# A change to a kernel

A Trainium2 kernel in Tile. Each change is traced through the code before it is run; then its result is given, and at the end why.

## The inputs

From the reference program:

~~~python
D_MODEL = 1024
BATCH = 1
SEQ = 512
DEPTH = 2
GRID_W = 64
CTX_LEN = 256
HEAD_DIM = 64
N_HEADS = D_MODEL // HEAD_DIM
HEADS_A = N_HEADS // 2
HEADS_B = N_HEADS - HEADS_A
GQA_GROUP = 4
KV_A = HEADS_A // GQA_GROUP
KV_B = HEADS_B // GQA_GROUP
WINDOW = 128
Q_BLOCK = 128
HEADS_C = D_MODEL // (2 * HEAD_DIM)
FFN_HIDDEN = ((8 * D_MODEL // 3 + 255) // 256) * 256
ROPE_THETA = 10000.0
EPS = 1e-6
NEG_INF = -1e30
N_EVEN = (DEPTH + 1) // 2
N_ODD = DEPTH // 2
EVEN_IN = (HEADS_A + 2 * KV_A + HEADS_B + 2 * KV_B) * HEAD_DIM
EVEN_OUT = (HEADS_A + HEADS_B) * HEAD_DIM
ODD_IN = 3 * 2 * HEADS_C * HEAD_DIM
ODD_OUT = HEADS_C * 2 * HEAD_DIM
kernel_name = "hybrid_dit_window_axial_diff_prefix"
_drawn_inputs = setup_inputs
def setup_inputs(seed: int = 0) -> dict:
    key = jax.random.key(seed)
    ks = jax.random.split(key, 26)
    f32 = jnp.float32
    def nrm(k, shape, s):
        return jax.random.normal(k, shape, f32) * s
    def gain(k, shape):
        return 1.0 + 0.02 * jax.random.normal(k, shape, f32)
    D, F, d = D_MODEL, FFN_HIDDEN, HEAD_DIM
    return {
        "x": nrm(ks[0], (BATCH, SEQ, D), 1.0),
        "c": nrm(ks[1], (BATCH, D), 1.0),
        "ctx": nrm(ks[2], (BATCH, CTX_LEN, D), 1.0),
        "c_ctx": nrm(ks[3], (D,), 1.0),
        "mod_w": nrm(ks[4], (DEPTH, D, 6 * D), 0.5 * D ** -0.5),
        "mod_b": nrm(ks[5], (DEPTH, 6 * D), 0.02),
        "norm_mix_w": gain(ks[6], (DEPTH, D)),
        "norm_ffn_w": gain(ks[7], (DEPTH, D)),
        "ev_w_in": nrm(ks[8], (N_EVEN, D, EVEN_IN), D ** -0.5),
        "ev_w_out": nrm(ks[9], (N_EVEN, EVEN_OUT, D), EVEN_OUT ** -0.5),
        "ev_qn_a": gain(ks[10], (N_EVEN, d)),
        "ev_kn_a": gain(ks[11], (N_EVEN, d)),
        "ev_qn_b": gain(ks[12], (N_EVEN, d)),
        "ev_kn_b": gain(ks[13], (N_EVEN, d)),
        "ev_sink_a": nrm(ks[14], (N_EVEN, HEADS_A), 0.5),
        "od_w_in": nrm(ks[15], (N_ODD, D, ODD_IN), D ** -0.5),
        "od_w_out": nrm(ks[16], (N_ODD, ODD_OUT, D), ODD_OUT ** -0.5),
        "od_qn": gain(ks[17], (N_ODD, d)),
        "od_kn": gain(ks[18], (N_ODD, d)),
        "od_lq1": nrm(ks[19], (N_ODD, d), 0.1),
        "od_lk1": nrm(ks[20], (N_ODD, d), 0.1),
        "od_lq2": nrm(ks[21], (N_ODD, d), 0.1),
        "od_lk2": nrm(ks[22], (N_ODD, d), 0.1),
        "od_subln": gain(ks[23], (N_ODD, 2 * d)),
        "ffn_w_in": nrm(ks[24], (DEPTH, D, 2 * F), D ** -0.5),
        "ffn_w_out": nrm(ks[25], (DEPTH, F, D), F ** -0.5),
    }
def setup_inputs(seed=0):
    import zlib
    import numpy as np
    out = dict(_drawn_inputs(seed))
    spreads = {}
    factors = {'norm_mix_w': 8.0,
     'norm_ffn_w': 6.625,
     'ev_qn_a': 8.0,
     'ev_kn_a': 8.0,
     'ev_qn_b': 8.0,
     'ev_kn_b': 8.0,
     'ev_sink_a': 8.0,
     'od_qn': 8.0,
     'od_kn': 8.0,
     'od_lq1': 8.0,
     'od_lk1': 8.0,
     'od_lq2': 37.516,
     'od_lk2': 8.0,
     'od_subln': 197.35}
    for name, (base, spread) in spreads.items():
        noise = np.random.default_rng([zlib.crc32(name.encode()), seed]).standard_normal(out[name].shape)
        drawn = base * np.exp(spread * noise) if base else spread * noise
        out[name] = __import__('jax').numpy.asarray(drawn.astype(out[name].dtype))
    for name, factor in factors.items():
        out[name] = (out[name] * factor).astype(out[name].dtype)
    return out
~~~

## The kernel

This version passes the check below. Parts that the changes do not touch are left out, as marked.

~~~python
import math
from contextlib import ExitStack
import numpy as np
import concourse.bass as bass
import concourse.tile as tile
from concourse import mybir
from concourse._compat import with_exitstack
F32 = mybir.dt.float32
F32R = mybir.dt.float32r
BF16 = mybir.dt.bfloat16
AF = mybir.ActivationFunctionType
ALU = mybir.AluOpType
AX = mybir.AxisListType
AP = bass.AP
P = 128
D = 1024
KT = D // P
SEQ = 512
CTX = 256
NT = (SEQ + CTX) // P
NTX = SEQ // P
TOK = SEQ + CTX
HD = 64
FFN = 2816
NF = FFN // P
EPS = 1e-6
NEG = -1e30
GRID_W = 64
THETA = 10000.0
CTX_FIRST = (4, 5, 0, 1, 2, 3)
# ... lines 31 to 37 stand in the diff
C_N = C_S4 + 4
def swap_pairs(ap):
    dims = [list(d) for d in ap.ap]
    step, n = dims[-1]
    return AP(ap.tensor, ap.offset + step, dims[:-1] + [[2 * step, n // 2], [-step, 2]])
# ... lines 43 to 48 left out
def backbone(es: ExitStack, tc: tile.TileContext, x, c, ctx, c_ctx, mod_w, mod_b, norm_mix_w, norm_ffn_w,
# ... lines 50 to 53 left out
    PSUM = bass.MemoryType.PSUM
    cp = es.enter_context(tc.tile_pool(name="cp", bufs=1))
    keep = es.enter_context(tc.tile_pool(name="keep", bufs=1))
    small = es.enter_context(tc.tile_pool(name="small", bufs=6))
    dram = es.enter_context(tc.tile_pool(name="dram", bufs=1, space=bass.MemoryType.DRAM))
    p_1 = es.enter_context(tc.tile_pool(name="p_1", bufs=1, space=PSUM))
    def score_banks():
        return tc.tile_pool(name="p_sc", bufs=2, space=PSUM, reuse_waits="tile")
    def block_banks():
        return tc.tile_pool(name="p_fb", bufs=2, space=PSUM, reuse_waits="tile")
    sc_pool = score_banks()
    p_sc = sc_pool.__enter__()
    turn = {"acc": 0, "tr": 0, "sum": 0}
    marks = {}
    def mark(ins):
        marks[ins.ins.engine] = ins.ins
        return ins
    def behind_marks():
        stack = ExitStack()
        for ins in marks.values():
            stack.enter_context(tc.issue_after(ins))
        return stack
    def phase_pool(name, side="left"):
        return tc.tile_pool(name=name, bufs=1, side=side, reuse_waits="tile")
    class Pool:
        def __init__(self, name, side="left"):
            self.cm = phase_pool(name, side)
            self.pool = self.cm.__enter__()
        def close(self):
            self.cm.__exit__(None, None, None)
    def raw_tile(shape, name):
        return keep.tile(shape, F32, name=name, tag="raw", bufs=2)
    def acc_tile(name, n=512, one=None):
        if one is None:
            one = turn["acc"] = 1 - turn["acc"]
        return p_1.tile([P, 512], F32, name=name, tag=f"acc{one}")[:, :n]
    def tr_tile(name, shape, dt=F32, one=None):
        if one is None:
            one = turn["tr"] = 1 - turn["tr"]
        return p_1.tile(shape, dt, name=name, tag=f"tr{one}")
# ... lines 94 to 98 left out
    rows = start.pool.tile([48, P], F32, name="rows")
    nc.scalar.dma_start(rows[0:8, :], c.rearrange("o (k p) -> (o k) p", p=P))
    nc.scalar.dma_start(rows[8:16, :], c_ctx.rearrange("(k p) -> k p", p=P))
    nc.scalar.dma_start(rows[16:32, :], norm_mix_w.rearrange("l (k p) -> (l k) p", p=P))
    nc.scalar.dma_start(rows[32:48, :], norm_ffn_w.rearrange("l (k p) -> (l k) p", p=P))
# ... lines 104 to 116 left out
    nc.scalar.activation(rows[0:16, :], rows[0:16, :], AF.Silu)
    pcol = tr_tile("pcol", [P, 48])
    nc.tensor.transpose(pcol, rows, ident[0:48, 0:48])
    cols = cp.tile([P, 48], F32, name="cols")
    nc.vector.tensor_copy(cols, pcol)
# ... lines 122 to 127 left out
    nc.vector.tensor_copy(s_pad[:, :, 0:2], cols[:, 0:16].rearrange("p (i k) -> p k i", i=2))
    sel2 = cst[:, C_S2:C_S2 + 2]
    def rsqrt(ss, n, inv, tag):
        r = small.tile([P, n], F32, name="rs_" + tag, tag="rs_" + tag)
        nc.gpsimd.tensor_scalar(r, ss, inv, EPS, ALU.mult, ALU.add)
        nc.gpsimd.tensor_tensor(r, r, neghalf[:, :n], ALU.pow)
# ... lines 134 to 144 stand in the diff
            w = new_tile([P, kp, width], "modw")
# ... lines 146 to 157 stand in the diff
        for b in range(nb):
            nc.tensor.transpose(pt[:, b, :], r[:, b * P:(b + 1) * P], ident)
        sums = small.tile([P, nb, 2], F32, name="modsum", tag="modsum", bufs=2)
        nc.vector.tensor_reduce(sums, pt.rearrange("p b (j c) -> p b c j", j=4)[:, :, 0:2, :], AX.X, ALU.add)
        add_mod(l, part, k0, k1, sums, 2)
    def mod_chunks_by_pool(chunks, pool):
        width = 256
        all_accs = []
        for l, part, n, streams in chunks:
            c0 = part * D + n * width
            accs = [pool.tile([P, width], F32, name="ma", tag="ma", bufs=4) for _ in range(streams)]
            for pc in range(2):
                w = pool.tile([P, 4, width], F32, name="modw", tag="mw", bufs=2)
                nc.sync.dma_start(
                    w, mod_w[l, pc * 4 * P:(pc + 1) * 4 * P, c0:c0 + width].rearrange("(j p) n -> p j n", p=P))
                for i, acc in reversed(list(enumerate(accs))):
                    pr = pool.tile([P, 4, width], F32, name="modp", tag="mp", bufs=1) if i else w
                    for k in range(4):
                        kk = 8 * i + 4 * pc + k
                        if i:
                            nc.gpsimd.tensor_scalar(pr[:, k], w[:, k], cols[:, kk:kk + 1], 1.0, ALU.mult, ALU.mult)
                        else:
                            nc.scalar.activation(pr[:, k], w[:, k], AF.Copy, scale=cols[:, kk:kk + 1])
                    nc.gpsimd.tensor_add(pr[:, 0:2], pr[:, 0:2], pr[:, 2:4])
                    if pc == 0:
                        nc.gpsimd.tensor_add(acc, pr[:, 0], pr[:, 1])
                    else:
# ... lines 185 to 190 stand in the diff
                             tile_position=(0, 32 * j))
# ... lines 192 to 197 stand in the diff
                             start=True, stop=True)
        i = 0
        for l, part, n, streams in chunks:
            add_mod(l, part, 2 * n, 2 * n + 2, ps[:, :, i:i + streams], streams)
            i += streams
    def add_mod(l, part, k0, k1, ps, streams):
        mc = modc[l][:, part, k0:k1, 0:streams]
        nc.vector.tensor_tensor(mc, ps, bc(bcol[:, l, part, k0:k1], 2, streams), ALU.add)
        if part in (1, 4):
            f = 0 if part == 1 else 1
            w0 = 16 + 16 * f + 8 * l
            nc.vector.scalar_tensor_tensor(aff[l][:, f, k0:k1, 0:streams], mc, 1.0,
                                           bc(cols[:, w0 + k0:w0 + k1], 2, streams), ALU.add, ALU.mult)
    def gate_row(l, part, i, pool, bank=None):
        ps = tr_tile("gps", [KT, P])
        nc.tensor.transpose(ps, modc[l][:, part, :, i], ident)
        row = small.tile([KT, P], F32, name="grow", tag="grow", bufs=2)
        nc.vector.tensor_copy(row, ps)
        mem = dram.tile([KT, P], F32, name="gmem", tag="gmem", bufs=2)
        nc.sync.dma_start(mem, row)
        g = pool.tile([P, D], F32, name=f"g{i}", tag=f"g{i}")
        nc.sync.dma_start(g, dram_rows(mem.rearrange("k p -> (k p)")))
        return g
    hT = [[keep.tile([P, KT, SEQ], F32R, name=f"hT{j}", tag=f"hT{j}"), None] for j in range(2)]
    def ctx_room(shape, dtype, name):
        return [keep.tile(shape, dtype, name=f"{name}{j}", tag=f"hTc{j}") for j in range(2)]
    def open_ctx():
        for j, new in enumerate(ctx_room([P, KT, TOK - SEQ], F32R, "hTc")):
            hT[j][1] = new
    open_ctx()
    def cols_T(j, s0, s1):
        return hT[j][0][:, :, s0:s1] if s1 <= SEQ else hT[j][1][:, :, s0 - SEQ:s1 - SEQ]
    def tile_T(j, t):
        return cols_T(j, t * P, (t + 1) * P)
    def norm_steps(t, xt, l, f, pool, tags=(("nh", 2), ("nhc", 2)), room=None):
        i = 0 if t < NTX else 1
        h, hc = room or (pool.tile([P, KT, P], F32, name=name, tag=tag, bufs=n)
# ... lines 235 to 238 left out
        r = rsqrt(ss, 1, 1.0 / D, "n")
        nc.gpsimd.tensor_scalar(h, xt, r, 1.0, ALU.mult, ALU.mult)
        yield
# ... lines 242 to 257 left out
        for _ in norm_steps(*args, **kw):
# ... lines 259 to 262 left out
        for c0 in range(0, n, m):
            c = (*[slice(None)] * (len(raw.shape) - 1), slice(c0, c0 + m))
            nc.gpsimd.tensor_sub(lo[c], raw[c], hi[c])
    def unit(pool, views, shape, bufs, name, sub=None, new_tile=raw_tile):
        raw = new_tile(shape, name + "r")
# ... lines 268 to 278 left out
    def load_x(t, back=False):
# ... lines 280 to 335 left out
    def rotate(raw, nq, nk, t, w, tb, pool):
# ... lines 337 to 344 left out
        parts = [p for p in ((0, 0, nq), (1, nq, nk)) if p[2]]
# ... lines 346 to 365 left out
    def residual(xt, ps, g, n, pool=None, eng=nc.vector, rb=2):
# ... lines 367 to 375 left out
    def weights0(b, wp, sub, new_tile=raw_tile):
        qc, kc, vc = ((b * 256, 512 + 64 * b, 640 + 64 * b) if b < 2 else
                      (768 + (b - 2) * 256, 1280 + 64 * (b - 2), 1408 + 64 * (b - 2)))
        ws = []
# ... lines 380 to 388 left out
    def in_proj0(b, ws, tabs, wp, st, qp):
# ... lines 390 to 393 left out
        late = None
        yield qs, kT, vv
        for t in CTX_FIRST:
# ... lines 397 to 412 left out
            def late(t=t, qd=qd, kd=kd):
# ... lines 414 to 426 left out
    def attend0(b, t, state, o_t, sink, negsink, mp):
# ... lines 428 to 447 left out
        for hp in range(2):
# ... lines 449 to 451 left out
            for hh in range(2):
                sc = p_sc.tile([P, 1024], F32, name="sc", tag="sc")
# ... lines 454 to 489 left out
        wide = mp.tile([P, 2, P], F32, name="wide", tag="wide")
# ... lines 491 to 520 left out
    def in_proj1(h, tabs, wp, st, wh, qp):
        wc, tb = tabs
        ws = []
# ... lines 524 to 533 left out
        late = None
        yield qs, kT, vv
        for t in CTX_FIRST:
# ... lines 537 to 557 left out
            def late(t=t, nq=nq, qd=qd if nq else None, kd=kd):
# ... lines 559 to 575 left out
    def attend1(h, t, state, o_t, nlam, subln, mp):
# ... lines 577 to 580 left out
        for a in range(2):
            sc = p_sc.tile([P, 1024], F32, name="sc", tag="sc")
# ... lines 583 to 618 left out
    def out_units(new_block, new_down, w_out):
        for k in range(KT):
            raw = raw_tile([P, D], "wor")
            nc.sync.dma_start(raw, w_out[0, k * P:(k + 1) * P, :])
            if k < KT // 2:
                u = []
                for c in range(2):
                    part = raw[:, c * 512:(c + 1) * 512]
# ... lines 627 to 636 left out
    class OutProj:
        def __init__(self, l, units, o_t, xs):
            self.l, self.units, self.ws, self.o_t, self.xs, self.g = l, units, [], o_t, xs, {}
        def gates(self, streams, pool, bank=None):
# ... lines 641 to 663 left out
        def some(self, ps, t, n, ks, first, last):
            ohi, olo = tile_T(0, t), tile_T(1, t)
            for k in ks:
                w = self.ws[k]
# ... lines 668 to 670 left out
                self.at = nc.tensor.matmul(ps, olo[:, k, :], a, start=False, stop=k == last)
        def begin(self, t, n, bank, ks=range(KT)):
            ps = acc_tile("ops", one=bank)
            self.some(ps, t, n, ks, ks[0], None)
            return ps
        def end(self, ps, t, n, ks, pool=None, add=nc.vector):
            self.some(ps, t, n, ks, None, ks[-1])
            residual(self.xs[t], ps, self.g[0 if t < NTX else 1], n, pool, add, 1)
        def sum(self, t, n, bank=None, pool=None, add=nc.vector, ks=range(KT)):
            ps = acc_tile("ops", one=bank)
            self.some(ps, t, n, ks, ks[0], ks[-1])
            residual(self.xs[t], ps, self.g[0 if t < NTX else 1], n, pool, add, 1)
        def sums(self, t, bank=None, pool=None, add=nc.vector, order=(range(KT), range(KT))):
            for n in range(2):
                self.sum(t, n, bank, pool, add, order[n])
        def last_sums(self, t):
            ohi, olo = tile_T(0, t), tile_T(1, t)
            ps = p_sc.tile([P, 1024], F32, name="ops", tag="sc")
            for k in range(KT):
                for x, j, q in ((ohi, 0, 0), (ohi, 1, 1), (olo, 0, 2)):
                    for n in range(2):
                        c = slice(n * 512, (n + 1) * 512)
                        nc.tensor.matmul(ps[:, c], x[:, k, :], self.ws[k][n][j],
                                         start=k == 0 and q == 0, stop=k == KT - 1 and q == 2)
            for n in range(2):
                residual(self.xs[t], ps[:, n * 512:(n + 1) * 512], self.g[0 if t < NTX else 1], n)
    chain = {}
    class Pinned:
        def __init__(self, eng):
            self.eng = eng
        def __getattr__(self, name):
            op = getattr(self.eng, name)
            def issue(*args, **kw):
                with tc.issue_after(chain[self.eng]) if self.eng in chain else ExitStack():
                    ins = op(*args, **kw)
                chain[self.eng] = ins.ins
                return ins
            return issue
    def ffn_by_blocks(l, xs, p_fb, new_blocks, new_down, fp, wr, rooms, done, ctx_part=None):
        half = KT // 2
        cols = SEQ // 2
        wf = ffn_w_in[l]
# ... lines 713 to 722 stand in the diff
            return raws
        def block():
            return [new_blocks(z) for z in "hl"]
        def halves(raw, a=nc.scalar, v=nc.vector):
            hi, lo = block()
# ... lines 728 to 730 left out
        def product(out, a, b, start=True, stop=True, eng=pe):
            for k in range(half):
                for x, y, q in ((a[0], b[0], 0), (a[0], b[1], 1), (a[1], b[0], 2)):
                    eng.matmul(out, x[:, k, :], y[:, k, :], start=start and k == 0 and q == 0,
                               stop=stop and k == half - 1 and q == 2)
        b11, b12, b21, b22 = ([hT[z][0][:, k * half:(k + 1) * half, c * cols:(c + 1) * cols] for z in range(2)]
                              for k in range(2) for c in range(2))
        rows = [[hT[z][0][:, k * half:(k + 1) * half, :SEQ] for z in range(2)] for k in range(2)]
        def places():
            return [p_fb.tile([P, SEQ], F32, name=n, tag=n) for n in ("pu", "pg")]
        def hidden(ps, a=nc.scalar, v=nc.vector, tiles=None, into=None):
            n = ps[0].shape[-1]
            sg = fp.tile([P, n], F32, name="sg", tag="sg", bufs=1)
            a.activation(sg, ps[1], AF.Silu)
            yield
            pu = ps[0]
            hi, lo = tiles or [fp.tile([P, n], F32R, name=f"hd{z}", tag=f"hd{z}", bufs=4) for z in "hl"]
            v.tensor_mul(pu, sg, pu)
            a.copy(hi, pu)
            yield
            v.tensor_sub(lo, pu, f32(hi))
            (hid if into is None else into).append((hi, lo))
        def first_pair():
            ws, ps = [], []
            for f in range(2):
                ws.append([[halves(r) for r in raw] for raw in load(f)])
                ps.append(places())
            for c, bs in enumerate(((b11, b21), (b12, b22))):
                for f in range(2):
                    for up in range(2):
                        for k in range(2):
                            product(ps[f][0 if up else 1][:, c * cols:(c + 1) * cols], ws[f][up][k], bs[k],
                                    k == 0, k == 1, nc.tensor)
            return ps
        def down(f, into=None):
            raw = raw_tile([P, D], "wdr")
            nc.sync.dma_start(raw, ffn_w_out[l, f * P:(f + 1) * P, :])
            yield
# ... lines 769 to 775 left out
        def group(t, n, keep):
# ... lines 777 to 780 left out
            acc = xs[t][:, n * 512:(n + 1) * 512]
# ... lines 782 to 792 left out
        def end(gen):
            for _ in gen:
                pass
# ... lines 796 to 799 left out
                f3, f4 = (wr.tile([P, half, cols], F32, name=f"tf{i}", tag="wr", bufs=4) for i in (2, 3))
# ... lines 801 to 817 left out
        todo, made = [], []
        class Weights:
            def __init__(self, f):
                (self.a11, self.a12), (self.a21, self.a22) = load(f)
                self.w = [None] * 7
            def combine(self, a, b, op):
                r = fp.tile([P, half, P], F32, name="ws", tag="ws", bufs=4)
# ... lines 825 to 835 left out
        def hi():
            if todo:
                w, i = todo.pop(0)
# ... lines 839 to 841 left out
                made.append((w.w[i], raw, i in (1, 2)))
        def lo():
            if made:
                (h, t), raw, by_pool = made.pop(0)
# ... lines 846 to 850 left out
        class Tile:
            def __init__(self, w, four=None):
                self.w = w.w
                self.ps = places()
                (self.e, self.b), (self.a, self.c) = ((p[:, :cols], p[:, cols:]) for p in self.ps)
                self.q, self.u, self.v, self.s = four or [fp.tile([P, cols], F32, name=n, tag=n, bufs=1) for n in "quvw"]
# ... lines 857 to 875 left out
                    dve.tensor_add(c, c, self.v)
                    self.rest = hidden(self.ps, act, dve)
                    next(self.rest)
        class Rest:
            def __init__(self, rest):
# ... lines 881 to 886 stand in the diff
            if last:
                next(last.rest)
            t.product(1)
            t.after(0)
            if last:
                end(last.rest)
# ... lines 893 to 900 left out
            end(groups[0])
# ... lines 902 to 912 left out
            end(groups[1])
            end(dn)
            after.sums1()
            if early:
                after.sums2()
            next(groups[2])
            t.after(4)
            lo()
            hi()
            t.product(5)
            end(groups[2])
# ... lines 924 to 937 stand in the diff
            order = ((0, 0), (0, 1), (1, 0), (0, 2), (0, 3), (1, 1), (0, 4), (1, 2), (0, 5), (0, 6),
                     (1, 3), (1, 4), (1, 5), (1, 6))
            for n, (second, i) in enumerate(order):
                if second and not b:
                    four = wr.tile([P, 4, cols], F32, name="quvw", tag="wr", bufs=4)
                    b = Tile(wb, [four[:, k] for k in range(4)])
                (b if second else a).product(i)
                if n == 0:
                    next(last.rest)
# ... lines 947 to 950 left out
                if n == 1:
                    end(last.rest)
                lo()
                hi()
                if n == 4:
                    wb.sums4()
                if n in (1, 2):
# ... lines 958 to 976 stand in the diff
                    end(a.rest)
            b.after(6)
            next(b.rest)
            end(b.rest)
            for r in res:
                end(r)
        hid, wd = [], []
        pending = [(t, n) for t in range(NTX) for n in range(2)]
        def plain(ws):
            ps = places()
            for up in range(2):
                for k in range(2):
# ... lines 989 to 996 stand in the diff
                self.w.append(block())
                a.copy(self.w[-1][0], self.raws[len(self.w) - 1])
            def lo(self):
                hi, lo = self.w[-1]
                dve.tensor_sub(lo, self.raws[len(self.w) - 1], f32(hi))
        def ctx_group(t, n, keep):
            turn["sum"] = (turn["sum"] + 1) % 4
            ps = p_1.tile([P, 512], F32, name="dps", tag=("acc0", "tr0", "acc1", "tr1")[turn["sum"]])
            for j in range(2):
                down_part(ps, chid[j], cwd[j], t, n, j == 0, j == 1)
            acc = cacc[t][:, n * 512:(n + 1) * 512]
            if keep:
                nc.scalar.copy(acc, ps)
            yield
            if not keep:
# ... lines 1012 to 1021 stand in the diff
            last = None
            four = [(t, n) for t in range(2) for n in range(2)]
            for f in range(NF):
                nxt = Plain((f + 1) % NF)
                d = down(f, cwd)
                next(d)
                two = [ctx_group(*tn, f < 4) for tn in four[f % 2 * 2:f % 2 * 2 + 2]] if f > 1 else []
                ps = [p[:, :width] for p in places()]
                for i in range(2):
                    product(ps[0], cur.w[i], ct[i], i == 0, i == 1)
                nxt.hi()
                if last:
                    next(last)
                nxt.lo()
                if last:
                    end(last)
# ... lines 1038 to 1041 left out
                for i in range(2):
                    product(ps[1], cur.w[2 + i], ct[i], i == 0, i == 1)
                for g in two[:1]:
                    end(g)
# ... lines 1046 to 1050 left out
                last = hidden(ps, nc.scalar, dve, None, chid)
                next(last)
                next(d)
                nxt.hi()
                nxt.lo()
                end(d)
                for g in two[1:]:
# ... lines 1058 to 1065 stand in the diff
            downs = [down(0), down(1)]
            for d in downs:
                next(d)
            ps = places()
            for i in range(2):
                product(ps[0], cur.w[i], rows[i], i == 0, i == 1)
            nxt.hi(act)
            next(last)
            nxt.lo()
            end(last)
# ... lines 1076 to 1080 left out
            for d in downs:
                end(d)
            tt.terms()
            for i in range(2):
                product(ps[1], cur.w[2 + i], rows[i], i == 0, i == 1)
            for _ in range(2):
# ... lines 1087 to 1090 left out
            for g in two:
                end(g)
            for t in range(2):
                pool.tensor_mul(cacc[t], cacc[t], g1)
                pool.tensor_add(cacc[t], cacc[t], xs[NTX + t])
            fp = ctx_part.end(cacc)
# ... lines 1097 to 1099 left out
            end(rest)
            xs = [keep.tile([P, D], F32, name=f"acc{t}", tag="xo", bufs=6) for t in range(NTX)]
            w = Weights(2)
            todo.extend((w, i) for i in range(7))
            cur = nxt
            ps = places()
            for i in range(2):
                product(ps[0], cur.w[i], rows[i], i == 0, i == 1)
# ... lines 1108 to 1111 left out
            for _ in range(4):
# ... lines 1113 to 1120 left out
            last = Rest(hidden(ps, act, dve))
# ... lines 1122 to 1127 left out
        else:
            first = first_pair()
            w2 = [[halves(r, act, dve) for r in raw] for raw in load(2)]
            end(hidden(first[0], act, dve, first_hid))
            for t in range(NTX):
                nc.sync.dma_start(out[0, t * P:(t + 1) * P, :], xs[t])
# ... lines 1134 to 1136 left out
            w3 = [[halves(r, act, dve) for r in raw] for raw in load(3)]
            end(hidden(first[1], act, dve))
            for d in downs:
                end(d)
            ps2 = plain(w2)
            tt.terms()
            for t, n in pending[:4]:
                end(group(t, n, True))
            w4 = Weights(4)
            w5 = Weights(5)
            todo.extend((w4, i) for i in range(7))
            end(hidden(ps2, act, dve))
# ... lines 1149 to 1158 left out
            for d in downs:
                end(d)
            rest = hidden(ps3, act, dve)
            next(rest)
            end(group(*pending[4], True))
            tt.split_last()
            end(group(*pending[5], True))
# ... lines 1166 to 1168 left out
            end(group(*pending[6], True))
            end(rest)
            hi()
            lo()
            end(group(*pending[7], True))
            w5.sums1()
            w5.sums2()
            del hid[:2], wd[:2]
# ... lines 1177 to 1189 stand in the diff
            if f < NF - 3:
                todo.extend((nxt, i) for i in range(7))
# ... lines 1192 to 1197 stand in the diff
            last = by_blocks(w, nxt, after, d, some, last, f == NF - 3)
# ... lines 1199 to 1205 stand in the diff
        last_two(w, nxt, dns, last)
        for part in range(2):
            four = pending[part * 4:part * 4 + 4]
            open_ = [p_1.tile([P, 512], F32, name="dps", tag=f"acc{i}") for i in range(2)]
            open_.extend(places())
            if part == 0:
# ... lines 1212 to 1214 left out
            for ps, (t, n) in zip(open_, four):
                for j in range(3 * (part == 0), 4):
                    down_part(ps, hid[j], wd[j], t, n, j == 0, j == 3)
                residual(xs[t], ps, g, n)
                done(xs, t, n)
    def block_rooms(pool, n):
        return lambda z: pool.tile([P, KT // 2, P], F32R, name="wb" + z, tag="wb" + z, bufs=n)
    def down_rooms(pool):
        return lambda z: pool.tile([P, D], F32R, name="wd" + z, tag="wd" + z, bufs=4)
    class Pairs:
        def __init__(self):
            self.new = self.last = None
        def push(self, gen):
            self.flush()
            self.new, self.last = gen, self.new
            next(gen)
            if self.last:
                next(self.last)
        def step(self):
            next(self.new)
            self.flush()
        def flush(self):
            for _ in self.last or ():
                pass
            self.last = None
        def end(self):
            self.flush()
            for _ in self.new:
                pass
    class Staggered:
        def __init__(self):
            self.last = ()
        def push(self, gen):
            next(gen)
            self.flush()
            self.last = gen
# ... lines 1251 to 1255 left out
        return start.pool.tile(shape, F32, name=name, tag="mw", bufs=6)
    def start_mod(n):
        for part in range(2):
            mod_chunk(0, part, n, raw_tile if n == 3 and part == 0 else start_tile, start.pool, f"acc{part}", p_sc)
    wp = Pool("mw0", "right")
    xs = {t: load_x(t) for t in CTX_FIRST[:2]}
# ... lines 1262 to 1268 left out
        nc.scalar.activation(h, xs[t], AF.Square, accum_out=ss)
# ... lines 1270 to 1287 left out
    ws = weights0(0, wp.pool, None, start_tile)
# ... lines 1289 to 1292 left out
    at = Pool("mix0")
# ... lines 1294 to 1301 left out
    for _ in proj:
# ... lines 1303 to 1305 left out
    for b in range(4):
# ... lines 1307 to 1309 left out
        if b < 3:
            if b == 1:
                tables0(1, tabs, wp.pool)
            ws = weights0(b + 1, wp.pool, nc.gpsimd.tensor_sub)
            proj = in_proj0(b + 1, ws, tabs, wq.pool, (even if b % 2 else odd).pool, (wq if b % 2 else odd).pool)
            nxt = next(proj)
        if b == 3:
# ... lines 1317 to 1324 left out
            xs = [None] * NT
            oproj = OutProj(0, out_units(new_block, new_down, ev_w_out), o_t, xs)
            oproj.gates(2, opa.pool, 0)
        for i, t in enumerate(order):
            for hp in range(2):
                if hp == 1:
                    att.step()
                elif t != order[0]:
                    att.push(attend0(b, t, state, o_t, sink, negsink, at.pool))
# ... lines 1334 to 1337 left out
                if b == 3 and hp == 0 and i == 2:
                    room = [z[:, 0] for z in ctx_room([P, 1, KT, P], F32, "nroom")]
# ... lines 1340 to 1344 left out
                if b == 3 and 2 <= i <= 3:
                    if hp == 0:
                        norm = norm_steps(order[i - 2], xs[order[i - 2]], 0, 1, None, room=room)
                        next(norm)
                    else:
                        for _ in norm:
                            pass
# ... lines 1352 to 1354 left out
            for _ in range(MODS0[b] if i % 2 or not proj else 0):
                if mods:
                    mod_chunk(*mods.pop(0), raw_tile, at.pool, "acc0")
        state = nxt
    att.end()
# ... lines 1360 to 1364 left out
    at.close()
    op = Pool("op0")
    for t in range(NTX, NT):
        norm_hT(t, xs[t], 0, 1, op.pool)
    op.close()
    sc_pool.__exit__(None, None, None)
    fb_pool = block_banks()
# ... lines 1372 to 1394 stand in the diff
            for m, t in zip(self.cx, acc):
                nc.sync.dma_start(m, t)
            fp.close()
# ... lines 1398 to 1403 stand in the diff
            for j, m in enumerate(self.cx):
                xt = wr.pool.tile([P, D], F32, name="cxb", tag="wr", bufs=4)
                nc.sync.dma_start(xt, m)
                norm_hT(NTX + j, xt, 1, 0, wr.pool, (("wr", 4), ("wr", 4)))
    def done0(acc, t, n):
        if n == 0:
            return
        nc.sync.dma_start(out[0, t * P:(t + 1) * P, :], acc[t])
        norm_hT(t, acc[t], 1, 0, wr.pool, (("wr", 4), ("wr", 4)))
    fp = Pool("ffn0c")
    rooms = []
    def new_room0(j):
        if j < 2:
            if not rooms:
                rooms.extend(ctx_room([P, 2, KT // 2, SEQ // 2], F32R, "tc"))
            return rooms[j][:, 0], rooms[j][:, 1]
        return [keep.tile([P, KT // 2, SEQ // 2], F32R, name=f"t3{z}", tag="xo", bufs=6) for z in "hl"]
    ffn_by_blocks(0, xs, fb_pool.__enter__(), new_block, new_down, fp.pool, wr.pool,
# ... lines 1422 to 1431 left out
    o_t = [keep.tile([P, D], F32, name=f"o{t}", tag="xo", bufs=6) for t in range(NTX)]
    tabs = head_tables(tab.pool, od_qn[0], od_kn[0], 2, 2)
    wp = Pool("mw1", "right")
    fp.close()
    wr.close()
    woe = Pool("woe")
    at = Pool("mix1")
    subln = at.pool.tile([P, P], F32, name="subln")
    nc.sync.dma_start(subln, dram_rows(od_subln[0]))
    nc.vector.tensor_scalar(subln, subln, 1.0 - LAM_INIT, None, ALU.mult)
    nlam = neg_lambda(at.pool)
    states = [Pool(f"state{i}") for i in range(3)]
    state = [None] * 8
    def stream():
        for h in range(8):
            proj = in_proj1(h, tabs, wp.pool, states[(7 - h) % 3].pool, wh, at.pool)
            state[h] = next(proj)
            yield from proj
# ... lines 1450 to 1457 left out
    xs = [None] * NTX
    early = []
    def in_ctx_room(shape):
        if not early:
            early.extend(ctx_room([P, 2, D], F32R, "woc"))
        both = early.pop(0)
# ... lines 1464 to 1466 left out
        return woe.pool if k < 2 else in_ctx_room if k < 4 else w1[0].pool
    def units1():
        subs = (by_pieces, by_pieces, by_pieces, by_pieces, None, nc.gpsimd.tensor_sub, None, nc.gpsimd.tensor_sub)
        for k in range(KT):
            def views(raw, k=k):
# ... lines 1472 to 1477 stand in the diff
        for t in range(NTX):
            att.push(attend1(h, t, state[h], o_t, nlam, subln, at.pool))
            if h == 6 and 1 <= t <= 2:
                oproj.weights(2, False)
            if h == 6 and t == 3:
                oproj.operand(0, 0, 7)
                ps = oproj.begin(0, 0, 0, range(4))
                with tc.issue_after(oproj.at.ins):
                    next(tiles)
            if h == 7 and t == 0:
# ... lines 1488 to 1493 left out
                w1.append(Pool("w1u", "right"))
# ... lines 1495 to 1499 left out
            if h == 7 and t == 1:
                oproj.operand(0, 7, KT)
                oproj.operand(1, 0, 7)
                with tc.high_priority(-1000):
                    oproj.end(ps, 0, 0, [7], opa.pool, nc.gpsimd)
            if h == 7 and t == 2:
                oproj.operand(1, 7, KT)
# ... lines 1507 to 1514 stand in the diff
    oproj.operand(3)
    norm1(0)
    oproj.sums(1, 0, opa.pool, nc.gpsimd)
    norm1(1)
    oproj.sums(2, 0, opa.pool, nc.gpsimd)
# ... lines 1520 to 1524 left out
    at.close()
    woe.close()
    w1.pop().close()
    blocks = Pool("w1b", "right")
    downs = Pool("w1d", "right")
    fp = Pool("ffn1")
    sc_pool.__exit__(None, None, None)
    fb_pool = block_banks()
    def new_room(j):
        if j < 2:
            if not rooms:
                rooms.extend(ctx_room([P, 2, KT // 2, SEQ // 2], F32R, "tc"))
            return rooms[j][:, 0], rooms[j][:, 1]
        return [keep.tile([P, KT // 2, SEQ // 2], F32R, name=f"t3{z}", tag="xo", bufs=6) for z in "hl"]
    rooms = []
    ffn_by_blocks(1, xs, fb_pool.__enter__(), block_rooms(blocks.pool, 9), down_rooms(downs.pool), fp.pool, fp.pool,
                  [lambda j=j: new_room(j) for j in range(3)],
                  lambda acc, t, n: nc.sync.dma_start(out[0, t * P:(t + 1) * P, n * 512:(n + 1) * 512],
                                                      acc[t][:, n * 512:(n + 1) * 512]))
    fb_pool.__exit__(None, None, None)
    fp.close()
    downs.close()
    blocks.close()
def _constants():
# ... lines 1549 to 1555 left out
    t = np.arange(SEQ)
# ... lines 1557 to 1575 left out
def kernel(**inputs):
# ... lines 1577 to 1582 left out
    arrays, args = {}, []
    for name in _INS:
        a = np.ascontiguousarray(inputs[name])
        arrays[f"in_{name}_dram"] = a
        args.append(nc.dram_tensor(f"in_{name}_dram", a.shape, _mybir.dt.from_np(a.dtype), kind="ExternalInput").ap())
    for i, (shape, dtype) in enumerate(_OUTS):
        dt = _mybir.dt.from_np(np.dtype(dtype))
        args.append(nc.dram_tensor(f"out_{i}_dram", shape, dt, kind="ExternalOutput").ap())
# ... lines 1591 to 1595 left out
~~~

## The check

Each version is built for the chip and then run in the instruction-level simulator with its race detector on. The run must end, and the outputs must be finite and agree with the reference within bounds. A version can fail by a data race, a semaphore race, a deadlock, NaN or inf, wrong values, a read of memory that it has not written, or a refusal by the build. The simulator fills memory that was never written with NaN and refuses most reads of bytes that still belong to an earlier tile. Tile gives a tile its slot at its first write; tiles of one tag take their slots in the order in which the code first writes them, while other ready work may be reordered; a deadlock over slots is found when the kernel is built.

## Change 1, to the kernel above

~~~diff
--- before.py
+++ after.py
@@ -31,7 +31,7 @@
 WBUF = 6
 PBUF = 4
 MODS0 = (0, 2, 2, 0)
-MODS1 = (0, 1, 1, 1, 1, 1, 1, 1, 2, 3, 0)
+MODS1 = (1, 1, 1, 1, 1, 1, 1, 1, 2, 2, 0)
 LAST_ORDER = (0, 1, 2, 4, 5, 3)
 LAM_INIT = 0.8 - 0.6 * math.exp(-0.3)
 C_ID, C_S2, C_ONE, C_S4 = 0, 128, 130, 258
@@ -134,11 +134,12 @@
         return r
     modc = [cp.tile([P, 6, KT, 2], F32, name=f"modc{l}") for l in range(2)]
     aff = [cp.tile([P, 2, KT, 2], F32, name=f"aff{l}") for l in range(2)]
-    def mod_chunk(l, part, n, new_tile, pool, bank, wide=None, room=("modr", 1)):
+    def mod_chunk(*args, **kw):
+        for _ in mod_steps(*args, **kw):
+            pass
+    def mod_steps(l, part, n, new_tile, pool, bank, wide=None, room=("modr", 1)):
         width, pieces = 256, 2
         c0 = part * D + n * width
-        ps = p_1.tile([P, width], F32, name="mod", tag=bank) if wide is None else \
-            wide.tile([P, 1024], F32, name="mod", tag="sc")[:, :width]
         kp = KT // pieces
         ws = []
         for pc in range(pieces):
@@ -146,12 +147,16 @@
             nc.sync.dma_start(
                 w, mod_w[l, pc * kp * P:(pc + 1) * kp * P, c0:c0 + width].rearrange("(j p) n -> p j n", p=P))
             ws.append(w)
+        yield
+        ps = p_1.tile([P, width], F32, name="mod", tag=bank) if wide is None else \
+            wide.tile([P, 1024], F32, name="mod", tag="sc")[:, :width]
         for i, k in enumerate([*range(kp, KT), *range(kp)]):
             j = i % 4
             nc.tensor.matmul(ps[32 * j:32 * j + 32, :], s_pad[:, k, :], ws[k // kp][:, k % kp, :],
                              start=i < 4, stop=i >= 4, tile_position=(0, 32 * j))
         r = pool.tile([P, width], F32, name="modr", tag=room[0], bufs=room[1])
         nc.scalar.copy(r, ps)
+        yield
         nb = width // P
         k0, k1 = n * nb, (n + 1) * nb
         pt = p_1.tile([P, nb, P], F32, name="modcol", tag=bank)
@@ -185,6 +190,43 @@
                         nc.gpsimd.tensor_add(pr[:, 0], pr[:, 0], pr[:, 1])
                         nc.gpsimd.tensor_add(acc, acc, pr[:, 0])
             all_accs.extend(accs)
+        yield
+        yield from mod_rows(chunks, all_accs)
+    def mods_by_vector(chunk, pool):
+        l, part, n, _ = chunk
+        width = 256
+        c0 = part * D + n * width
+        acc = pool.tile([P, width], F32, name="ma", tag="ma", bufs=2)
+        def load(pc):
+            w = raw_tile([P, 4, width], "modw")
+            nc.sync.dma_start(
+                w, mod_w[l, pc * 4 * P:(pc + 1) * 4 * P, c0:c0 + width].rearrange("(j p) n -> p j n", p=P))
+            return w
+        def add(w, pc):
+            for k in range(4):
+                s = cols[:, 4 * pc + k:4 * pc + k + 1]
+                if pc or k:
+                    nc.vector.scalar_tensor_tensor(acc, w[:, k], s, acc, ALU.mult, ALU.add)
+                else:
+                    nc.vector.tensor_scalar(acc, w[:, k], s, 1.0, ALU.mult, ALU.mult)
+        w = load(0)
+        yield
+        with behind(nc.vector):
+            add(w, 0)
+        w = load(1)
+        yield
+        with behind(nc.vector):
+            add(w, 1)
+        yield
+        with behind(nc.tensor):
+            for _ in mod_rows([chunk], [acc]):
+                pass
+        yield
+    def behind(eng):
+        last = next((i for i in reversed(nc.cur_bb.bb.instructions) if i.engine == eng.engine), None)
+        return tc.issue_after(last) if last is not None else ExitStack()
+    def mod_rows(chunks, all_accs):
+        width = 256
         ps = tr_tile("modrow", [P, width])
         for j, acc in enumerate(all_accs):
             nc.tensor.matmul(ps[32 * j:32 * j + 32, :], cst[:, C_ONE:C_ONE + 32], acc, start=True, stop=True,
@@ -192,6 +234,7 @@
         m = len(all_accs)
         r = all_accs[0]
         nc.scalar.copy(r[:32 * m], ps[:32 * m])
+        yield
         ps = tr_tile("modcol", [P, 2, m])
         for b in range(2):
             nc.tensor.matmul(ps[:, b, :], r[:32 * m, b * P:(b + 1) * P], cst[:32 * m, C_S4:C_S4 + m],
@@ -713,10 +756,10 @@
         pe, dve, act, pool = (Pinned(e) for e in (nc.tensor, nc.vector, nc.scalar, nc.gpsimd))
         sub, add = ALU.subtract, ALU.add
         first_hid = None if ctx_part else [fp.tile([P, SEQ], F32R, name=f"hd{z}", tag=f"hd{z}", bufs=4) for z in "hl"]
-        def load(f):
+        def load(f, room=None):
             raws = []
             for up in range(2):
-                raw = wr.tile([P, KT, P], F32, name="wr", tag="wr", bufs=4)
+                raw = room([P, KT, P], "wr") if room else wr.tile([P, KT, P], F32, name="wr", tag="wr", bufs=4)
                 c0 = up * FFN + f * P
                 nc.sync.dma_start(raw, wf[:, c0:c0 + P].rearrange("(j p) n -> p j n", p=P))
                 raws.append((raw[:, :half], raw[:, half:]))
@@ -881,6 +924,7 @@
                 self.rest = rest
         def by_blocks(w, nxt, after, dn, groups, last, early):
             t = Tile(w)
+            back = resumed(0, dve, raw_tile) if early else None
             t.product(0)
             nxt.sums3()
             hi()
@@ -924,14 +968,21 @@
             lo()
             if not early:
                 after.sums2()
+            if early:
+                next(back)
+                next(back)
             t.product(6)
             t.after(5)
             hi()
             lo()
             next(groups[3])
             t.after(6)
+            if early:
+                end(back)
             end(groups[3])
             return t
+        def wr_room(shape, name):
+            return wr.tile(shape, F32, name=name, tag="wr", bufs=4)
         def last_two(wa, wb, dns, last):
             a, b = Tile(wa), None
             res = []
@@ -958,19 +1009,20 @@
                     next(dns[0])
                 if n == 3:
                     end(dns[0])
-                    res.append(resumed(0))
-                if n == 8 and ctx_part:
-                    ctx_part.back()
+                    res.append(resumed(1, pool, wr_room))
                 if n in (4, 5):
                     next(dns[1])
                 if n == 6:
                     end(res.pop())
+                    res.append(resumed(2, pool, wr_room))
                 if n == 7:
                     end(dns[1])
-                    res.extend((resumed(1), resumed(2)))
+                if n == 9:
+                    end(res.pop())
                 if n == 10:
-                    end(res.pop(0))
-                    res.append(resumed(3))
+                    res.append(resumed(3, dve, wr_room))
+                if n == 10 and ctx_part:
+                    ctx_part.back()
                 if n == 11:
                     next(a.rest)
                 if n == 12:
@@ -989,8 +1041,8 @@
                     product(ps[0 if up else 1], ws[up][k], rows[k], k == 0, k == 1)
             return ps
         class Plain:
-            def __init__(self, f):
-                gate, up = load(f)
+            def __init__(self, f, room=None):
+                gate, up = load(f, room)
                 self.raws = [*up, *gate]
                 self.w = []
             def hi(self, a=nc.scalar):
@@ -1012,10 +1064,15 @@
                 dve.tensor_add(acc, acc, ps)
         if ctx_part:
             width = TOK - SEQ
+            ctx_part.begin(fp)
+            for n, tag in ((4, "hd"), (1, "sg")):
+                for z in "hl"[:n]:
+                    fp.tile([P, TOK - SEQ], F32R if n > 1 else F32, name=tag, tag=tag + z if n > 1 else tag, bufs=n)
+            fp.tile([P, D], F32, name="g1", tag="g1")
             cacc = [fp.tile([P, D], F32, name="cacc", tag="cacc", bufs=2) for _ in range(2)]
             ct = [[hT[z][1][:, k * half:(k + 1) * half, :] for z in range(2)] for k in range(2)]
             chid, cwd = [], []
-            cur = Plain(0)
+            cur = Plain(0, raw_tile)
             for _ in range(4):
                 cur.hi()
                 cur.lo()
@@ -1058,8 +1115,7 @@
                     end(g)
                 if f % 2 and f > 1:
                     del chid[:2], cwd[:2]
-                if f % 2 == 0:
-                    ctx_part.middle(f // 2, fp)
+                ctx_part.middle(f, fp)
                 cur = nxt
             g1 = gate_row(l, 5, 1, fp)
             nxt = Plain(1)
@@ -1177,13 +1233,14 @@
             w, nxt = w4, w5
             last = None
             first = 4
-        def resumed(t):
-            xr = raw_tile([P, D], "xr")
+        def resumed(t, eng, room):
+            xr = room([P, D], "xr")
             nc.sync.dma_start(xr, out[0, t * P:(t + 1) * P, :])
             def rest():
                 yield
-                pool.tensor_mul(xs[t], xs[t], g)
-                pool.tensor_add(xs[t], xs[t], xr)
+                eng.tensor_mul(xs[t], xs[t], g)
+                yield
+                eng.tensor_add(xs[t], xs[t], xr)
             return rest()
         for f in range(first, NF - 2):
             after = Weights(f + 2)
@@ -1192,6 +1249,8 @@
             else:
                 todo.extend(((nxt, 0), (nxt, 1), (after, 0), (nxt, 2), (nxt, 3), (after, 1), (nxt, 4), (after, 2),
                              (nxt, 5), (nxt, 6), (after, 3), (after, 4), (after, 5), (after, 6)))
+            if f == NF - 4:
+                g = gate_row(l, 5, 0, fp)
             d = down(f)
             next(d)
             some = [group(*tn, f < 4) for tn in pending[f % 2 * 4:f % 2 * 4 + 4]]
@@ -1199,7 +1258,6 @@
             w, nxt = nxt, after
             if f % 2:
                 del hid[:2], wd[:2]
-        g = gate_row(l, 5, 0, fp)
         dns = [down(NF - 2), down(NF - 1)]
         for d in dns:
             next(d)
@@ -1372,23 +1430,38 @@
     wr = Pool("wr0")
     parts = [(1, part, n, 2 if part < 2 else 1) for part in range(3) for n in range(4)]
     class CtxPart:
-        def middle(self, p, pool):
-            if p == 0:
-                with tc.issue_after(chain[nc.tensor]):
+        def begin(self, pool):
+            self.late = []
+            self.rows = [(0, 5, n) for n in range(4)]
+            for tag, n, shape in (("mw", 2, [P, 4, 256]), ("mp", 1, [P, 4, 256]), ("ma", 4, [P, 256])):
+                pool.tile(shape, F32, name=tag, tag=tag, bufs=n)
+        def middle(self, f, pool):
+            todo, self.late = self.late, []
+            for k, steps in todo:
+                if k > f:
+                    self.late.append((k, steps))
+                    continue
+                with behind(nc.tensor):
+                    if next(steps, self) is not self:
+                        self.late.append((f + 1, steps))
+            if f == 0:
+                with behind(nc.tensor):
                     for t in LAST_ORDER[2:]:
                         if t < NTX:
                             norm_hT(t, xs[t], 0, 1, pool, (("mw", 2), ("mp", 1)))
-                for n in range(4):
-                    mod_chunk(0, 5, n, lambda shape, name: pool.tile(shape, F32, name=name, tag="mw", bufs=2), pool,
-                              f"tr{n % 2}", room=("ma", 4))
-                return
-            if p == 2:
+            if f == 4:
                 for t in range(NTX):
                     nc.sync.dma_start(out[0, t * P:(t + 1) * P, :], xs[t])
-            n = MODS1[p]
-            if n:
-                mod_chunks_by_pool(parts[:n], pool)
+            if f % 2 == 0 and MODS1[f // 2]:
+                n = MODS1[f // 2]
+                steps = mod_chunks_by_pool(parts[:n], pool)
                 del parts[:n]
+                next(steps)
+                self.late.append((f + 3, steps))
+            if f % 4 == 3 and self.rows:
+                steps = mod_steps(*self.rows.pop(0), raw_tile, pool, "tr0", room=("ma", 4))
+                next(steps)
+                self.late.append((f + 1, steps))
         def end(self, acc):
             nonlocal fp
             self.cx = [dram.tile([P, D], F32, name=f"cx{j}", tag=f"cx{j}") for j in range(2)]
@@ -1398,6 +1471,10 @@
             fp = Pool("ffn0")
             for z in "hl":
                 fp.pool.tile([P, SEQ], F32R, name=f"hd{z}", tag=f"hd{z}", bufs=4)
+            fp.pool.tile([P, KT // 2, P], F32, name="ws", tag="ws", bufs=4)
+            fp.pool.tile([P, SEQ], F32, name="sg", tag="sg", bufs=1)
+            for z in "quvw":
+                fp.pool.tile([P, SEQ // 2], F32, name=z, tag=z, bufs=1)
             return fp.pool
         def back(self):
             open_ctx()
@@ -1472,6 +1549,7 @@
                 yield raw, od_w_out[0, k * P:(k + 1) * P, :]
             yield unit(out_pool(k), views, [P, D], 2 if k < 2 else 4, "wo", subs[k])
     oproj = OutProj(1, units1(), o_t, xs)
+    moving = []
     def norm1(t):
         norm_hT(t, xs[t], 1, 1, opa.pool, tags=(("nh", 2), ("nhc", 2)))
     for h in range(8):
@@ -1507,8 +1585,12 @@
                 oproj.operand(2, 0, 7)
                 with tc.high_priority(-1000):
                     oproj.sum(0, 1, 0, opa.pool, nc.gpsimd)
-            if 1 <= h <= 4 and t < 3:
-                mod_chunk(1, 3 + (3 * h + t - 3) // 4, (3 * h + t - 3) % 4, raw_tile, at.pool, "acc0")
+            step = h * NTX + t
+            for m in moving:
+                next(m, None)
+            if step % 2 == 0 and step < 24:
+                moving.append(mods_by_vector((1, 3 + step // 8, step // 2 % 4, 1), at.pool))
+                next(moving[-1])
             emit((h + 1) * NT + 2 + (2, 3, 5, 6)[t])
     att.flush()
     oproj.operand(2, 7, KT)
~~~

### Trace

1. Hunks in order.
   - `MODS1` becomes `(1,1,1,1,1,1,1,1,2,2,0)`.
   - `mod_chunk` wraps a new generator `mod_steps`, with yields after the loads and after the copy out of PSUM.
   - `mod_chunks_by_pool` becomes a generator and ends in `yield from mod_rows(...)`. `mods_by_vector` (tags `ma`, `raw`) and `behind` are new.
   - `mod_rows` has a yield between the row copy and the `modcol` matmuls.
   - `load`, `Plain` and `resumed` take a room or an engine. The first tile is resumed in `by_blocks`, the others in `last_two`, tiles 1 and 2 at new places.
   - `gate_row(l, 5, 0, fp)` moves to `f == NF - 4`.
   - `CtxPart` gets `begin` and a `late` list, and `middle` is called at every `f`.
   - `end` reserves more tags in `ffn0`.
   - The layer 1 attention loop drives `moving`.

2. `mod_steps` through `mod_chunk`: the `for _ in mod_steps(*args, **kw)` loop drains the generator, so `start_mod` and the `MODS0` call still do all the work. The PSUM tile is now requested after the loads, and its first write is still the matmul. Nothing goes missing here.

3. Do the chunks issued from `parts` number twelve? `parts` holds parts 0, 1 and 2 with four `n` each. `MODS1` sums to 8 + 4 = 12, as did the old tuple. Indices `f // 2` from 0 to 7 take parts 0 and 1, one chunk each. Index 8 (f = 16) takes part 2, n = 0 and 1. Index 9 (f = 18) takes part 2, n = 2 and 3. All twelve are started.

4. Are all twelve finished? Resumptions of one `mod_chunks_by_pool` generator:
   - Resumption 1 runs the DMAs and multiplies, up to the `yield` after the chunk loop.
   - Resumption 2 enters `mod_rows`: row matmuls, `nc.scalar.copy(r[:32 * m], ps[:32 * m])`, then `yield`.
   - Resumption 3 runs the `modcol` matmuls and `add_mod(l, part, 2 * n, 2 * n + 2, ...)`, the only write to `modc`, then ends.

   `middle` makes the first with `next(steps)` and records `self.late.append((f + 3, steps))`. The second comes at the call f+3. It returns None, which is not `self`, so `self.late.append((f + 1, steps))` puts the third at the call f+4.

5. Running this by hand. f = 0: the second is at 3, the third at 4, where `add_mod` writes part 0, columns 0 and 1. f = 8: second at 11, third at 12. f = 16: second at 19, third at 20, where part 2 columns 0 to 3 are written. f = 18: second at 21, third due at 22.

   The loop is `for f in range(NF)` with `NF = FFN // P = 2816 // 128 = 22`, so the last call is `ctx_part.middle(21, fp)`. The entry `(22, steps)` stays in `self.late`.

6. Does anything else drain `late`? The printed `end` makes `self.cx`, copies the accumulators out, closes `fp`, opens `ffn0` and reserves tags. It never names `self.late`. `back` opens the context rooms and then writes norms. `late` is a new attribute, so the left-out lines, which the change does not touch, cannot name it. The part 2, n = 2 and 3 chunks therefore never reach `add_mod`, and `modc[1][:, 2, 4:8, 0]` is not written by this path.

7. Does another writer fill those bytes? The attention loop issues `(1, 3 + step // 8, step // 2 % 4, 1)` for steps 0, 2, ..., 22, which is parts 3, 4 and 5 only. `mod_rows` for f = 16 writes `2 * n` to `2 * n + 2` with n = 0 and 1, that is columns 0 to 3. The `MODS0` and starting chunks are layer 0 in the printed `start_mod`; the `mods` list itself is left out, but `parts` in the old code was the layer 1 list with all of part 2. `modc` is a `cp` tile, and no clearing of it is printed.

8. Who reads them? `gate_row` transposes `modc[l][:, part, :, i]`, all eight columns. The layer 1 output projection is `OutProj(1, ...)`, whose `gates` body is left out. Part 5 is the FFN gate by the printed `gate_row(l, 5, ...)` calls, and part 1 and part 4 carry the scales in `add_mod`, so part 2 is the attention gate of layer 1. Every `residual` of that projection multiplies by `self.g`. The transpose reads bytes that no instruction ever wrote. A transpose is a matmul against an identity by the Trainium skill's TensorE page; NaN there goes into PSUM and, if nothing stops it, into the gate row and then into `xs`.

9. Remaining places. The part 5 rows of layer 0: `mod_steps` starts at f = 3, 7, 11 and 15, matmuls run one call later and the column sums two later, so the last ends at 17. `gate_row(l, 5, 1, fp)` after the loop finds them written. That chain closes.

10. `raw` slots while `mod_steps` holds both: at f = 3 it loads two pieces, and the `wdr` DMA of `down(4)` waits for the matmuls traced at the end of iteration 4. Printed PE work of iteration 4 uses `cur.w`, split in iteration 3, and `ctx_group` uses earlier `chid` and `cwd` pairs. Neither needs `wdr` of f = 4, so no cycle shows.

11. `ma` with four slots: at f = 4 the accumulators of f = 2 (two), the row of `mod_steps` (one) and two new ones want five. The fifth waits for the reads traced at call 5, which depend on older tiles only, so it is a delay. `behind` depends on the builder's instruction list, which the printed lines do not settle.

12. `mods_by_vector`: a start at step s loads, s+1 and s+2 add, s+3 writes `modc`, s+4 ends. The last start, step 22, writes at 25, which is h = 6, t = 1. Two `ma` slots serve because the rows of one chunk are issued at s+3, before the new start at s+4. That one finishes, unlike the f = 18 chunk.

13. `resumed(0, ...)` at f = NF - 3 = 19: the groups of odd f cover `pending[4:8]`, t = 2 and 3, so the groups of tile 0 are complete after f = 18. `g` is set at f = 18, before the call. In `last_two` each remaining generator is drained by `end`. Tile order holds.

14. Weighing: the lost third resumption is certain on every schedule, since it is a trace-time count. A deadlock over slots, found at build, would come before it but no printed cycle supports one. The forecast is a read of never-written `modc[1]` part 2 columns in the layer 1 gate; the NaN fill makes the same fault appear as NaN right after.

Verdict before the run: it reads memory that it has not written, or goes out of bounds (chance of passing: 4 in 100).

### Result

The version produced NaN or inf.

~~~text
NonfiniteError: gps_16704 has 512 nan elements, 50%
~~~

## Trying a fix

Steps 5 to 8 found it. `gps` is `[KT, P]`, 8 by 128; its 512 NaN elements, 50%, are four rows, matching `modc[1][:, 2, 4:8, 0]`, which the entry left at 22 never wrote. `end` must drain `self.late` before `fp.close()`, whatever the schedule in `MODS1`.

~~~diff
--- before.py
+++ after.py
@@ -1465,4 +1465,9 @@
         def end(self, acc):
             nonlocal fp
+            for _, steps in self.late:
+                with behind(nc.tensor):
+                    for _ in steps:
+                        pass
+            self.late = []
             self.cx = [dram.tile([P, D], F32, name=f"cx{j}", tag=f"cx{j}") for j in range(2)]
             for m, t in zip(self.cx, acc):
~~~

The drain issues the last `modcol` matmuls and `add_mod` while the `ma` row still lives in `fp`, so all eight columns of part 2 exist before the layer 1 gate reads them. It adds one `tr_tile` turn, which shifts later `tr0` and `tr1` choices and could disturb PSUM slots. The failing version built and ran into `gps`, so later layer 1 code remains unproved; a hidden fault there is the main risk. Chance of passing: 84 in 100.

The patched version passed the check.

The pass confirms that the undrained generator was the fault, and that the extra `tr_tile` turn and the later layer 1 code hold in the simulator; the patched version was not run on a chip. The patch cures the fault, since `add_mod` now fills the last columns. The third stage of that chunk now comes in `end`, after the loop, and so still apart from the second stage at call 21. Starting the last two chunks earlier through `MODS1` would be another place to mend.

## Why change 1 failed

A generator does only the work up to the `yield` that its last resumption reaches, and a tile column that no instruction writes keeps whatever the memory held. Before the change `mod_chunks_by_pool` was an ordinary call that finished at once, so the place of a chunk in `MODS1` could not cut it short.

That the layer 1 attention gate is the `gate_row` that met the gap is likely; its call is left out. By the code, a chip would skip the same writes and use stale bytes as half of a gate (not run).

The trace in hindsight. The forecast named the right fault; the check reported it as NaN, as step 14 allowed, and not as the read of unwritten memory that the verdict line names. Steps 4 and 5 decided it, and they hold. Step 8 rested on left-out lines, since the body of `gates` is not printed, and its further spread into `xs` was not shown: the message stops at `gps`. Step 10's doubt over `raw` slots, step 11's wait for a fifth `ma` slot and the effect of `behind` are settled for the build and simulator by the patched version, which keeps all three.

To carry over. When a call is turned into a generator resumed by a loop, compute the trip of the last resumption for the last item started, compare it with the loop's final index, and look for code that drains what remains.
